# A change to a kernel

A Trainium2 kernel in raw Bass. Each change is traced through the code before it is run; then its result is given, and at the end why.

## The inputs

From the reference program:

~~~python
D_MODEL = 2048
BATCH = 1
SEQ = 256
DEPTH = 2
D_MIX = D_MODEL
EPS = 1e-6
SWA_HEAD_DIM = 64
SWA_HEADS = D_MIX // 2 // SWA_HEAD_DIM
SWA_KV_HEADS = 4
SWA_GROUP = SWA_HEADS // SWA_KV_HEADS
SWA_WIDTH = SWA_HEADS * SWA_HEAD_DIM
SWA_KV_WIDTH = SWA_KV_HEADS * SWA_HEAD_DIM
WINDOW = 128
ROT_DIM = SWA_HEAD_DIM // 4
ROPE_THETA = 500000.0
SG_WIDTH = D_MIX // 4
SG_GROUPS = 8
SG_GROUP_DIM = SG_WIDTH // SG_GROUPS
SG_CHUNK = 128
GLA_HEADS = 4
GLA_WIDTH = D_MIX // 4
GLA_DV = GLA_WIDTH // GLA_HEADS
GLA_DK = GLA_DV // 2
GLA_KEY_WIDTH = GLA_HEADS * GLA_DK
GLA_GATE_RANK = 16
GLA_GATE_TAU = 16.0
GLA_CHUNK = 64
IN_SIZES = (SWA_WIDTH, SWA_KV_WIDTH, SWA_KV_WIDTH,
            SG_WIDTH, SG_WIDTH,
            GLA_KEY_WIDTH, GLA_KEY_WIDTH, GLA_WIDTH,
            GLA_GATE_RANK,
            D_MIX)
IN_PROJ_WIDTH = SWA_WIDTH + 2 * SWA_KV_WIDTH + 2 * SG_WIDTH + 2 * GLA_KEY_WIDTH + GLA_WIDTH + GLA_GATE_RANK + D_MIX
CHUNK = 64
Q_BLOCK = 128
HA = 8
HB = 4
def setup_inputs(seed=0):
    out = dict(first_inputs(seed))
    for name, value in second_inputs(seed + 1).items():
        if name != "x":
            out[name + "_2"] = value
    return out
def setup_inputs(seed=0):
    import zlib
    import numpy as np
    out = dict(_drawn_inputs(seed))
    spreads = {}
    factors = {'swa_sinks': 7.861,
     'sg_ln_g': 6.328,
     'sg_ln_b': 8.0,
     'gla_b_gate': 3.141,
     'gla_norm_g': 2.973,
     'attn_norm_2': 3.655,
     'q_a_norm_2': 8.0,
     'kv_a_norm_2': 8.0,
     'lambda_q1_2': 7.929,
     'lambda_q2_2': 3.064,
     'lambda_k2_2': 3.648,
     'diff_subln_2': 5.616,
     'rel_bias_2': 7.268,
     'final_norm_2': 2.797}
    for name, (base, spread) in spreads.items():
        noise = np.random.default_rng([zlib.crc32(name.encode()), seed]).standard_normal(out[name].shape)
        drawn = base * np.exp(spread * noise) if base else spread * noise
        out[name] = __import__('jax').numpy.asarray(drawn.astype(out[name].dtype))
    for name, factor in factors.items():
        out[name] = (out[name] * factor).astype(out[name].dtype)
    return out
~~~

## The kernel

This version passes the check below. Parts that the changes do not touch are left out, as marked.

~~~python
# ... lines 1 to 4 stand in the diff
from concourse import mybir
F32 = mybir.dt.float32
F32R = mybir.dt.float32r
I32 = mybir.dt.int32
ACT = mybir.ActivationFunctionType
ALU = mybir.AluOpType
AX = mybir.AxisListType
P = 128
TOK = 2
D = 2048
KC = D // P
DEPTH = 2
# ... lines 17 to 23 left out
COLS = 512
LINE = 512
HD = 64
QH, KVH = 16, 4
C_Q, C_K, C_V, C_SU, C_SV, C_CQ, C_CK, C_CV, C_CG, C_Z = 0, 1024, 1280, 1536, 2048, 2560, 2816, 3072, 3584, 3600
# ... lines 29 to 31 left out
LEVELS = 7
# ... lines 33 to 44 left out
for _name, _n in (("ident", 128), ("inv_freq", HALF), ("ones", 128), ("swa", 256), ("chunk", 256), ("tril", 128),
# ... lines 46 to 50 left out
def constants():
# ... lines 52 to 60 left out
    put("swa", np.where((dist >= 0) & (dist < P), 0.0, -BIG))
# ... lines 62 to 73 left out
    for n in range(1, LEVELS + 1):
# ... lines 75 to 96 left out
def weight_products():
    for q in range(QUARTERS):
        yield f"in{'abcd'[q]}0", "w_in", 0, q * QC, QC, 0, C_Z, C_Z // 8
    yield "z0", "w_in", 0, 0, KC, C_Z, D, COLS
    yield "out0", "w_out", 0, 0, KC, 0, D, COLS
    rest = C_Z - 3 * COLS
    yield "in1", "w_in", 1, 0, KC, 0, 3 * COLS, COLS
    yield "rest1", "w_in", 1, 0, KC, 3 * COLS, rest, rest // 6
# ... lines 105 to 126 left out
def heads_apart(w, first):
    v = w.reshape(*w.shape[:2], HA, -1)
    return np.concatenate([part.reshape(*w.shape[:2], -1) for part in (v[..., :first], v[..., first:])], axis=2)
class Job:
# ... lines 131 to 141 left out
    def steps(self):
# ... lines 143 to 149 left out
def build(nc, io):
    ctx = ExitStack()
    with ctx:
        cursor = [(nc.sbuf_base + 63) // 64 * 64]
        made = {}
        def at(name, shape, dt, offset):
# ... lines 156 to 159 left out
        def sb(name, shape, dt=F32):
            t = at(name, shape, dt, cursor[0])
            cursor[0] += (4 * words(shape) + 31) // 32 * 32
            return t
        class Area:
            def __init__(self, start):
                self.start = self.end = start
            def __call__(self, name, shape, dt=F32):
                t = at(name, shape, dt, self.end)
# ... lines 169 to 192 left out
        w_lo = at("w_lo", [P, RAW_SLOTS, GROUP], F32R, cursor[0] - 4 * RAW_SLOTS * GROUP)
# ... lines 194 to 202 left out
        proj = A1("proj", [P, TOK, W1])
# ... lines 204 to 209 left out
        levels = A1("levels", [P, P + LEVELS * P // 2], I32)
        sgwT = at("sgwT", [P, SGG, P], F32, A1.end)
# ... lines 212 to 232 left out
        xn = proj[:, :, C_Z:C_Z + D]
        gate_row = proj[:, :, D:D + GROUP]
        gp = [proj[:, i // 2, D + i % 2 * COLS:D + (i % 2 + 1) * COLS] for i in range(4)]
        gate_out = nc.dram_tensor("gate_out", (DEPTH, D), F32, kind="Internal").ap()
        out_sb = proj
# ... lines 238 to 246 left out
        q_rope = at("q_rope", [P, TOK, HA, ROPE], F32, A2.end - 4 * 4 * COLS)
        probs2T = A2("probs2T", [P, 2, COLS])
        k_rope = at("k_rope", [P, TOK, 2, ROPE], F32, A2.end - 4 * 2 * COLS)
# ... lines 250 to 252 left out
        kaT2 = at("kaT2", [P, 4, 2 * P], F32, A2.end)
        kaT = A2("kaT", [P, HA, 2 * P])
        rt = at("rt", [P, 2, COLS], F32, A2.end)
# ... lines 256 to 272 left out
        assert A3.end <= hT_at + 2 * 4 * KC * 2 * P
        for area, end in ((A1, nc.sbuf_usable_end), (A2, nc.sbuf_usable_end), (A2m, nc.sbuf_usable_end),
                          (A1k, A1.end), (A2v, kv_at + 4 * 2 * HA * VA)):
            assert area.end <= end, (area.start, area.end, end)
        ps = ctx.enter_context(nc.psum_tensor("ps", [P, 8, COLS], F32))
# ... lines 278 to 280 left out
        class S:
            x_landed = sem("x_landed")
            const_landed = sem("const_landed")
            pinned_copied = sem("pinned_copied")
# ... lines 285 to 293 left out
            dve_evacuated = sem("dve_evacuated")
# ... lines 295 to 332 left out
            gelu_ready = sem("gelu_ready")
# ... lines 334 to 345 left out
        jobs = {}
# ... lines 347 to 358 left out
        def pace(total, steps):
            return [(s + 1) * total // steps - s * total // steps for s in range(steps)]
        def plan(*parts, mods=()):
            steps = []
            for job, times in parts:
                job.L, job.T = state["L"] + len(steps), state["T"]
                job.E = state[job.evac]
                n = job.tiles * len(job.groups)
                steps += [(job, q, times[q] if q < len(times) else 0) for q in range(n)]
                state["T"] += job.turns
                state[job.evac] += job.turns
                jobs[job.name] = job
                order.append(job)
            loaded = 0
            for step, (_, _, times) in enumerate(steps):
# ... lines 374 to 377 left out
                while loaded <= min(step + AHEAD, len(steps) - 1):
                    job, q, _ = steps[loaded]
                    i, j = job.steps()[q]
# ... lines 381 to 386 left out
            state["L"] += len(steps)
# ... lines 388 to 396 left out
        def product(name, lhs, **how):
            _, _, _, chunks, col0, ncols, width = shapes[name]
            return Job(name, io[f"w_{name}"], chunks, ncols, width, lhs, col0=col0, **how)
        parts = [(product(f"in{'abcd'[q]}0", hT, lhs0=q * QC, evac="dve" if q else "act", pinned=True),
                  pace(16, 13) if q < QUARTERS - 1 else pace(14, 16)) for q in range(QUARTERS)]
        parts += [(product("z0", hT), [1, 1] + pace(13, 12) + pace(13, 17)),
                  (product("out0", hT, evac="dve", tail=1), pace(32, 30))]
        parts += [(product("in1", hT, swept=True), [0] + pace(22, 16)),
                  (product("rest1", hT), pace(16, 48)),
                  (product("z1", hT), pace(16, 32)),
                  (product("out1", hT, evac="dve", tail=TAIL), ())]
        cT = (cT_hi, cT_lo)
        for l in range(DEPTH):
            parts += [(job, ()) for job in (
                product(f"c2{l}", hT), product(f"in2{l}", hT),
                product(f"uqn{l}", cT), product(f"uqr{l}", cT), product(f"ukn{l}", cT, lhs0=3),
                product(f"uv{l}", cT, lhs0=3), product(f"rest2{l}", hT),
                *[product(f"{name}{l}", hT, lhs0=k0, evac="dve") for name, k0 in (("oa", 0), ("ob", 8), ("oc", 12))],
                *[job for h in range(2) for job in (
                    product(f"up{l}{h}", hT, evac="dve", paired=h == 0),
                    product(f"down{l}{h}", (uT_hi, uT_lo), evac="dve", tail=TAIL if l == DEPTH - 1 and h else 0))])]
        plan(*parts, mods=mods)
        assert not mods
        def each_group(jobs_):
            for job in jobs_:
                for q, (i, j) in enumerate(job.steps()):
                    yield job, i, j, job.L + q
        lead_first, lead_at = {}, {}
        def lead(name, *steps, first=0, at=lead_at):
            for b, L in enumerate(steps):
                at.setdefault(L, []).append((jobs[name], first + b))
        def after(name, *steps):
            return [jobs[name].L + k for k in steps]
        for name in ("ina0", "in1", "c20"):
            lead(name, *after(name, 0), at=lead_first)
        lead("ina0", *after("ina0", 0), first=1)
        lead("in1", *after("in1", 0, 5, 8, 11, 14, 17, 20), first=1)
        lead("c20", *after("c20", 0, 1, 2, 3, 4, 5, 6), first=1)
        for q, name in enumerate(("inb0", "inc0", "ind0")):
            lead(name, *after(name, -2, -1), first=2 * q + 2)
        for l in range(DEPTH):
# ... lines 438 to 440 left out
            lead(f"ob{l}", *after(f"ob{l}", -4, -3), first=4)
            lead(f"oc{l}", *after(f"oc{l}", -4, -3), first=6)
            lead(f"up{l}0", *after(f"up{l}0", -4, -3, -2, -1, 0, 1, 2, 3))
        lead("c21", *after("c21", -8, -7, -6, -5, -4, -3, 3, 4))
        led = {job.name for at in (lead_first, lead_at) for steps in at.values() for job, _ in steps}
        y_at = {L: (l, k) for l in range(DEPTH) for k, L in enumerate(after(f"out{l}", -9, -5, 1))}
        ups = [jobs[f"up{l}{h}"] for l in range(DEPTH) for h in range(2)]
        up_at = {job.L + job.steps().index((i, len(job.groups) - 1)) + (1 if job.paired and i == 0 else 2): (job, i)
# ... lines 449 to 451 left out
        def ahead(jobs_):
            groups = list(each_group(jobs_))
            upto = 0
            for q, group in enumerate(groups):
                end = min(q + AHEAD + 1, len(groups))
                yield (*group, [(job, j, L) for job, i, j, L in groups[upto:end]])
                upto = end
        def take(steps, k):
            for _ in range(k):
                next(steps)
        def finish(steps):
            for _ in steps:
                pass
        def shares(weights):
            return [sum(weights[:k + 1]) / sum(weights) for k in range(len(weights))]
        class Walk:
            def __init__(self, *steps):
                self.steps, self.at = steps, 0
            def upto(self, L):
                while self.at < L:
                    for s_ in self.steps:
                        next(s_)
                    self.at += 1
            def follow(self, places, mixer):
                for q in places:
# ... lines 477 to 488 stand in the diff
            if job.swept and i == 2 or pinned(job, i):
                return 4 + t
            return 2 * ((job.T + i) % 2) + t
        jobs_tailed = [job.name for job in order if job.tail]
        def tile_multiplied(job, i):
            return job.L + job.steps().index((i, len(job.groups) - 1)) + 1
        block = ctx.enter_context(nc.Block())
        class Mixer:
            def __init__(self, heads, dv, scale, probs, probsT, halved=False):
                self.lags = [2] * DEPTH
                self.halved = halved
                self.heads, self.dv, self.scale, self.probs, self.probsT = heads, dv, scale, probs, probsT
                if halved:
                    self.groups = [(t, list(range(h + a, h + 2 * size, 2))) for t, size in ((0, 4), (1, 2))
                                   for h in range(0, heads, 2 * size) for a in range(2)]
                    return
                self.groups = [(t, list(range(h, h + size))) for t, size in ((0, 4), (1, 2)) for h in range(0, heads, size)]
            def e(self, g):
                t, hs = self.groups[g]
                width = (t + 1) * P + (1 if self is swa else 0)
                return self.probs[g % len(self.probs)][:, 0:len(hs) * width].rearrange("p (h k) -> p h k", h=len(hs))
            def slots(self, l):
                return (len(self.prep) + 1) // 2 + len(self.groups) + self.lags[l]
        def repeat(ap, times):
            return ap.unsqueeze(1).broadcast_to([ap.shape[0], times, ap.shape[-1]])
        def spread(ap, times):
            return ap.unsqueeze(2).broadcast_to([ap.shape[0], ap.shape[-1], times])
# ... lines 516 to 527 left out
        swa = Mixer(QH, HD, HD ** -0.5, (probs[:, 0], probs[:, 1], probs_more, probs_last), probsT, halved=True)
        swa.half_q = lambda h: q1T[:, h // 2]
        swa.half_k = lambda h: k1T[:, h // (QH // KVH)]
        swa.v = lambda h, kk: proj[:, kk, C_V + (h // 4) * HD:C_V + (h // 4 + 1) * HD]
        swa.prep = head_pairs(proj, C_Q, P, P, QH // 2, q1T)
        swa.prep += [([(0, P, flat(k1T[:, h:h + 2]))], [keys2[t][:, (h + a) * P:(h + a + 1) * P] for a in range(2) for t in range(TOK)])
                     for h in range(0, KVH, 2)]
        swa.masks = lambda t, hs: [(0, len(hs), repeat(K["swa"][:, (1 - t) * P:], len(hs)))]
        swa.out = lambda t, hs: proj[:, t, C_Q:C_Q + QH * HD].rearrange("p (h d) -> p h d", d=HD)[:, hs[0]:hs[-1] + 1:2]
# ... lines 537 to 541 left out
        mla.prep = ([([(0, P, flat(qrT[:, h:h + 2]))], [q_rope[:, t, 2 * (h + a):2 * (h + a) + 2].rearrange("p h d -> p (h d)")
# ... lines 543 to 552 left out
        dif.prep = head_pairs(proj2, C_QB, P, P, 4, qaT)
        dif.prep += [([(0, P, flat(kaT2[:, h:h + 2]))], [proj2[:, t, C_KB + (h + a) * P:C_KB + (h + a + 1) * P]
# ... lines 555 to 560 left out
        chk.scores = lambda t, hs: own(chk, t, hs)
        chk.v = lambda h, kk: proj2[:, kk, C_VC + h * P:C_VC + (h + 1) * P]
        chk.prep = head_pairs(proj2, C_QC, P, P, 4, qaT) + head_pairs(proj2, C_KC, P, P, 4, kaT)
        chk.masks = lambda t, hs: [(0, len(hs), bias_c[:, hs[0]:hs[0] + len(hs), (1 - t) * P:])]
        chk.out = lambda t, hs: proj2[:, t, C_QC + hs[0] * P:C_QC + (hs[-1] + 1) * P].rearrange("p (h d) -> p h d", d=P)
        def halves_of(v, lev):
            b = v.rearrange("p k (b n) -> p (k b) n", n=2 ** lev)
            return b[:, :, 0:2 ** lev // 2], b[:, :, 2 ** lev // 2:]
        def early(v, lev, all_of_it=False):
            if lev > LEVELS:
                return v[:, :, 0:P]
            return v if all_of_it else halves_of(v, lev)[0]
# ... lines 573 to 586 stand in the diff
        def rows_value(block, l, part=None):
# ... lines 588 to 595 stand in the diff
        def places(l, at):
            return [jobs[f"rest2{l}"].L + q for q in at]
        def rstd_value(l, k):
            return 11 + 4 * l + k + 1
        def x_complete(eng, l, half):
            if half == 1:
                eng.wait_ge(S.dve_evacuated, jobs[f"oc{l}"].E + 4)
            elif l:
                eng.wait_ge(S.dve_evacuated, jobs[f"down{l - 1}1"].E + 4)
            else:
                eng.wait_ge(S.x_ready, 4 * DEPTH)
        @block.sync
# ... lines 608 to 626 left out
        def _(pool):
            n = Tally()
            def rsqrt(cnt, at=0):
                pool.wait_ge(S.var_ready, n(S.var_ready))
                pool.tensor_tensor(stat[:, 8 + at:8 + at + cnt], stat[:, at:at + cnt], minus_half[:, 0:cnt], ALU.pow
# ... lines 632 to 636 left out
            pool.wait_ge(S.group_multiplied, jobs["ind0"].L)
# ... lines 638 to 643 left out
            for l in range(DEPTH):
# ... lines 645 to 652 left out
                pool.wait_ge(S.neg_max_ready, len(swa.groups) * l + 1)
# ... lines 654 to 672 left out
            pool.wait_ge(S.group_multiplied, jobs["down11"].L)
# ... lines 674 to 677 left out
        def _(act):
# ... lines 679 to 690 left out
            def evacuate(job, i):
                act.wait_ge(S.group_multiplied, tile_multiplied(job, i))
                kind, l = job.kind, job.layer
                if kind == "ina":
                    for t in range(TOK):
                        c = i * job.width
                        a = act.activation(proj[:, t, c:c + job.width], ps[:, bank(job, i, t), 0:job.width], ACT.Copy)
                    a.then_inc(S.act_evacuated, 1)
                    return
                if kind in ("in", "rest"):
                    c0, c1 = job.col0 + i * job.width, job.col0 + (i + 1) * job.width
                    pieces = [(max(c0, a), min(c1, b), g) for a, b, g in ((0, C_SU, False), (C_SU, C_CQ, True), (C_CQ, C_Z, False))
                              if max(c0, a) < min(c1, b)]
                    pieces = [(t, *piece) for t in range(TOK) for piece in pieces]
                    for k, (t, a, b, g) in enumerate(pieces):
                        ins = act.activation(proj[:, t, a:b], ps[:, bank(job, i, t), a - c0:b - c0],
                                             ACT.Gelu_apprx_tanh if g else ACT.Copy)
# ... lines 708 to 716 left out
                for t in range(TOK):
# ... lines 718 to 720 left out
                    if kind == "z":
                        dst, f = proj[:, t, c:c + job.width], ACT.Silu
# ... lines 723 to 770 left out
            def squares_of(job, i, junk):
                act.wait_ge(S.dve_evacuated, job.E + i + 1)
# ... lines 773 to 810 left out
            def wide():
                prev = None
                for job, i, j, L, splits in ahead(order):
# ... lines 814 to 829 left out
                    last = len(job.groups) - 1
                    if prev and (j == min(5 if job.kind == "c2" else 1, last) or job.swept):
# ... lines 832 to 838 left out
                    if j == last:
# ... lines 840 to 852 left out
            def attention(m, l):
                for i, (parts, sources) in enumerate(m.prep):
                    parts_copy(parts, len(sources) * P)
                    if i % 2 or i == len(m.prep) - 1:
                        yield
                if m.halved:
                    for s in range(0, len(m.groups) + 2, 2):
                        for g in (s - 2, s - 1) if s else ():
                            bank_copy(m.probsT[:, g % 2])
                        for g in (s, s + 1) if s < len(m.groups) else ():
                            exponentials(m, g)
                        yield
                        yield
                    return
                for s in range(len(m.groups) + m.lags[l]):
                    g = s - m.lags[l] + 1
                    if 0 <= g < len(m.groups):
                        bank_copy(m.probsT[:, g % 2])
                    if s < len(m.groups):
                        exponentials(m, s)
                    yield
# ... lines 874 to 883 left out
            def gla(l):
# ... lines 885 to 887 left out
                bank_copy(gk[:].rearrange("p k n -> p (k n)"))
                act.wait_ge(S.gla_logits, l + 1)
                link(act.activation(f(gle[:, 0]), f(gle[:, 0]), ACT.Exp, scale=-1.0))
                act.activation(f(gle[:, 0]), f(gle[:, 0]), ACT.Ln, bias=K["ones"][:, 0:1]).then_inc(S.gla_ln, 1)
                yield
                yield
                for lev in range(1, LEVELS + 2):
                    act.wait_ge(S.gla_dist, n(S.gla_dist))
                    if lev >= 3:
                        act.wait_ge(S.gla_scaled, l * (LEVELS + 1) + lev - 2)
                    act.activation(f(glf[:, lev % 2]), f(gle[:, lev % 2]), ACT.Exp, scale=-1.0 / 16).then_inc(S.gla_factor, 1)
                    yield
# ... lines 900 to 920 stand in the diff
                    yield
                yield from gla(l)
            def mla_steps(l):
                act.wait_ge(S.lam_in, l + 1)
                act.activation(stat[:, 48:50], stat[:, 48:50], ACT.Exp).then_inc(S.lam_exp, 1)
                yield
                yield
                yield from attention(mla, l)
            def dif_steps(l):
                yield from attention(dif, l)
                yield
                yield
            def chk_steps(l):
                yield
                yield from attention(chk, l)
# ... lines 936 to 940 left out
            act.wait_ge(S.x_landed, 16)
            walk = Walk(wide())
            for l in range(DEPTH):
                walk.upto(jobs["in1"].L if l else 0)
                if l == 0:
                    for i in range(D // COLS):
                        square_sums(i, x, probs[:, 0, 0:COLS])
                    act.wait_ge(S.rstd_ready, 1)
                    for i in range(D // COLS):
                        for t in range(TOK):
                            k = slice(i * COLS, (i + 1) * COLS)
                            a = act.activation(xn[:, t, k], x[:, t, k], ACT.Copy, scale=stat[:, 8 + t:9 + t])
# ... lines 953 to 960 stand in the diff
                walk.upto(jobs[f"out{l}"].L + 6)
                act.wait_ge(S.gate_written, 16 * (l + 1))
                act.dma_start(gate_row, gate_out[l].partition_broadcast(P).rearrange("p (t n) -> p t n", t=TOK)
                              ).then_inc(S.gate_landed, 16)
            walk.upto(jobs["c20"].L)
            act.wait_ge(S.small_landed, 16 * 6)
            for l in range(DEPTH):
                c2, oc_, up = (jobs[name] for name in (f"c2{l}", f"oc{l}", f"up{l}0"))
                walk.upto(c2.L + 2)
                if l == 0:
                    for i in range(D // COLS):
                        walk.upto(c2.L + 7 + i)
                        act.wait_ge(S.x_ready, 4 * (DEPTH - 1) + i + 1)
                        square_sums(i, x, probs2[:, 0])
                else:
                    squares_of(jobs[f"down{l - 1}1"], 3, probs2[:, 0])
                walk.upto(c2.L + 18)
                act.wait_ge(S.act_step, n.so_far(S.act_step))
                act.wait_ge(S.act_evacuated, c2.E + 2)
# ... lines 980 to 983 left out
                walk.follow(places(l, MLA_AT), mla_steps(l))
                walk.follow(places(l, DIF_AT), dif_steps(l))
                walk.follow(places(l, CHK_AT), chk_steps(l))
                for i in range(D // COLS):
                    walk.upto(up.L + 2 + i)
                    squares_of(oc_, i, kv[:, 1, 0:COLS])
            walk.upto(state["L"])
# ... lines 991 to 996 left out
        def _(dve):
# ... lines 998 to 1015 left out
            def tail(job, t):
# ... lines 1017 to 1021 left out
                if job.kind == "out":
# ... lines 1023 to 1031 left out
                    if t:
                        scaled_sum(job, i, 1).then_inc(S.dve_evacuated, 1)
                        dve.wait_ge(S.dve_evacuated, job.E + i + 1)
                    else:
                        dve.wait_ge(S.dve_evacuated, job.E + i)
# ... lines 1037 to 1050 left out
                dve.wait_ge(S.dve_evacuated, job.E + i)
# ... lines 1052 to 1069 left out
            def square_u(job, i):
                dve.wait_ge(S.u_copied, up_tiles(job, i))
                b, v = bank(job, i, 0), u[:, i % 2]
                dve.tensor_tensor(v, ps[:, b:b + 2, 0:2 * P], v, ALU.add).then_inc(S.dve_evacuated, 1)
                dve.wait_ge(S.dve_evacuated, job.E + i + 1)
# ... lines 1075 to 1079 left out
            def evacuate(job, i):
                dve.wait_ge(S.group_multiplied, tile_multiplied(job, i))
                if job.E + i:
                    dve.wait_ge(S.dve_evacuated, job.E + i)
                if job.kind == "out":
# ... lines 1085 to 1088 left out
                    a.then_inc(S.dve_evacuated, 1)
                    return
                if job.kind in ("inb", "inc", "ind"):
                    if job.kind == "inb":
                        dve.wait_ge(S.act_evacuated, jobs["ina0"].E + i + 1)
                    v, b = proj[:, :, i * job.width:(i + 1) * job.width], bank(job, i, 0)
                    dve.tensor_tensor(v, v, ps[:, b:b + TOK, 0:job.width], ALU.add).then_inc(S.dve_evacuated, 1)
# ... lines 1096 to 1104 left out
                a.then_inc(S.dve_evacuated, 1)
# ... lines 1106 to 1140 left out
            def y_part(l, k):
                at0, c, w = ((0, C_Q, 1024), (1024, C_SU, COLS), (1536, C_CV, COLS))[k]
                y = proj[:, :, C_Z + at0:C_Z + at0 + w]
                dve.wait_ge(S.act_evacuated, jobs[f"z{l}"].E + k + 2)
                dve.tensor_tensor(y, y, proj[:, :, c:c + w], ALU.mult).then_inc(S.y_ready, 1)
            def wide():
                prev = None
                for job, i, j, L, splits in ahead(order):
# ... lines 1149 to 1164 left out
                    last = len(job.groups) - 1
                    if prev and (j == (0 if prev[0].kind in ("ob", "oc") else min(2 if job.kind == "out" else 1, last)) or job.swept):
# ... lines 1167 to 1172 left out
                    if j == last:
# ... lines 1174 to 1179 left out
            def final_columns(i, t):
                dve.wait_ge(S.rows_landed, 16 * (ROWS1 * DEPTH + ROWS2 * DEPTH + 1))
                dve.wait_ge(S.dve_evacuated, jobs["down11"].E + i + 1)
# ... lines 1183 to 1214 left out
                dve.tensor_tensor(out_at(0, half), a, b, ALU.subtract)
                return dve.tensor_tensor(out_at(half, 2 * half), c, d, ALU.add)
            def attention(m, l, meanwhile=()):
                meanwhile = iter(meanwhile)
                for i in range((len(m.prep) + 1) // 2):
                    if i and not m.halved:
                        next(meanwhile, None)
                    yield
                if not m.halved:
                    finish(meanwhile)
                if m.halved:
                    for s_ in range(0, len(m.groups) + 2, 2):
# ... lines 1227 to 1238 stand in the diff
                    if s_ < len(m.groups):
                        softmax(m, l, s_)
                    if s_ >= m.lags[l]:
                        out(m, s_ - m.lags[l])
                    yield
            def softmax(m, l, g):
                t, hs = m.groups[g]
                nk, nh, r = (t + 1) * P, len(hs), g % 4
                b = dve_bank()
                s = ps[:, b].rearrange("p (h k) -> p h k", h=nh)
                e = m.e(g)
                if m is swa:
# ... lines 1251 to 1259 left out
            def out(m, g):
# ... lines 1261 to 1266 left out
                drained(dve.tensor_tensor(m.out(t, hs), o, spread(rec, m.dv), ALU.mult))
            def differences(g):
                t, hs = dif.groups[g]
                nh, r = len(hs), g % 4
                first, second = (ps[:, dve_bank(), 0:nh * P].rearrange("p (h d) -> p h d", h=nh) for _ in range(2))
# ... lines 1272 to 1274 left out
                drained(dve.tensor_tensor(o, first, spread(srec[:, r, 0:nh], P), ALU.mult))
# ... lines 1276 to 1279 left out
            def rotation1(l):
                if l:
                    dve.wait_ge(S.act_evacuated, jobs[f"in{l}"].E + 3)
                else:
                    dve.wait_ge(S.dve_evacuated, jobs["ind0"].E + 3)
                heads = QH + KVH
                tmp = [v.rearrange("p (h n) -> p h n", h=heads) for v in rotation_tmp]
                for t in range(TOK):
                    qk = proj[:, t, 0:heads * HD].rearrange("p (h d) -> p h d", d=HD)
# ... lines 1289 to 1292 left out
                for t in range(TOK):
                    k = proj[:, t, C_K:C_V].rearrange("p (h d) -> p h d", d=HD).unsqueeze(2).broadcast_to([P, KVH, 2, HD])
# ... lines 1295 to 1297 left out
            def spatial_norm(l):
                v = proj[:, :, C_SV:C_SV + COLS]
                if l:
                    dve.wait_ge(S.act_evacuated, jobs[f"rest{l}"].E + 3)
                else:
                    dve.wait_ge(S.gelu_ready, 1)
# ... lines 1304 to 1324 left out
            def spatial(l):
                if l:
                    norm = spatial_norm(l)
                    next(norm)
                    yield
                    next(norm)
                    spatial_mask(l)
                    yield
                    finish(norm)
# ... lines 1334 to 1336 left out
                for half in range(2):
                    b = dve_bank()
                    for j in range(4):
                        g = 4 * half + j
                        u = proj[:, :, C_SU + g * SGD:C_SU + (g + 1) * SGD]
# ... lines 1342 to 1347 left out
            def dist(lev):
                e = gle[:, lev % 2]
                if lev <= LEVELS:
# ... lines 1351 to 1359 left out
            def scaled(lev):
                q, e, o = gq[:], glf[:, lev % 2], qlev[:, lev % 2]
                if lev <= LEVELS:
# ... lines 1363 to 1372 left out
            def consume(lev):
                if lev > LEVELS:
# ... lines 1375 to 1389 left out
            def gla(l):
# ... lines 1391 to 1410 left out
                for lev in range(1, LEVELS + 2):
                    dve.wait_ge(S.gla_factor, n(S.gla_factor))
                    scaled(lev)
                    if lev + 2 <= LEVELS + 1:
# ... lines 1415 to 1418 left out
                consume(LEVELS + 1)
# ... lines 1420 to 1428 left out
                for t in range(TOK):
                    y = proj[:, t, C_CV:C_CV + COLS].rearrange("p (h d) -> p h d", h=GH)
                    link(dve.tensor_tensor(y, oc[:, t * COLS:(t + 1) * COLS].rearrange("p (h d) -> p h d", h=GH),
                                           spread(stat[:, 8 + 4 * t:12 + 4 * t], GDV), ALU.mult))
                    link(dve.tensor_tensor(y, y, repeat(gnorm[:, l], GH), ALU.mult))
                yield
            def mixers1(l):
                if l:
                    yield from rotation1(l)
                    yield
                else:
                    dve.wait_ge(S.small_landed, 16 * 6)
                    yield
                yield from attention(swa, l, () if l else spatial_norm(l))
                yield from spatial(l)
                yield from gla(l)
            def mla_steps(l):
                dve.wait_ge(S.rows_landed, rows_value(2, l, "first"))
                link(dve.tensor_tensor(lamt[:], lam4[:, 0:2], lam4[:, 2:4], ALU.mult))
                dve.tensor_reduce(stat[:, 48:50], lamt[:], AX.X, ALU.add).then_inc(S.lam_in, 1)
                dve.wait_ge(S.act_evacuated, jobs[f"uv{l}"].E + 2)
# ... lines 1450 to 1464 left out
                yield from attention(mla, l)
            def dif_steps(l, lam_init):
                yield from attention(dif, l)
                dve.wait_ge(S.act_evacuated, jobs[f"rest2{l}"].E + 5)
# ... lines 1469 to 1477 left out
                for t in range(TOK):
                    link(dve.tensor_tensor(yd[t], yd[t], spread(stat[:, 8 + 4 * t:12 + 4 * t], P), ALU.mult))
# ... lines 1480 to 1482 left out
            def chk_steps(l):
# ... lines 1484 to 1486 left out
                yield from attention(chk, l)
# ... lines 1488 to 1514 left out
            link(dve.memset(mod_part[:].rearrange("p l k h -> p (l k h)"), 0.0))
            for m in mods_first[0:4:2]:
                mod_pair(*m)
            x_variance()
            for m in mods_first[4::2]:
                mod_pair(*m)
            walk = Walk(wide())
            for l in range(DEPTH):
                o = jobs[f"out{l}"]
                if l:
                    dve.wait_ge(S.squares_ready, n(S.squares_ready, 2))
                    token_variance(1, 2)
# ... lines 1527 to 1539 stand in the diff
                link(dve.tensor_tensor(gcol[:], mod_part[:, l, g, 0], mod_part[:, l, g, 1], ALU.add))
                link(dve.tensor_tensor(gcol[:], gcol[:], cols1[:, l, 48:64], ALU.add))
                dve.tensor_tensor(gcol[:], gcol[:], cols1[:, l, 74:90], ALU.mult).then_inc(S.gate_ready, 1)
                walk.upto(o.L + 32)
                if l:
                    walk.upto(jobs["c20"].L + 1)
                    update_tiles(l, (2, 3))
                dve.wait_ge(S.x_ready, 4 * (l + 1))
            for l in range(DEPTH):
                lam_init = 0.8 - 0.6 * math.exp(-0.3 * l)
                c2, up = jobs[f"c2{l}"], jobs[f"up{l}0"]
                walk.upto(c2.L + (2 if l else 11))
                x_variance()
                walk.upto(c2.L + 18)
                dve.wait_ge(S.squares_ready, n(S.squares_ready, 4))
                variance([(4, 6, C_CKV), (6, 8, C_KR - C_CKV)])
                walk.upto(c2.L + 19)
# ... lines 1557 to 1560 left out
                walk.follow(places(l, MLA_AT), mla_steps(l))
# ... lines 1562 to 1565 left out
                walk.follow(places(l, DIF_AT), dif_steps(l, lam_init))
                walk.follow(places(l, CHK_AT), chk_steps(l))
                walk.upto(up.L + 6)
                x_variance()
                walk.upto(up.L + 12)
                rstd()
                dve.tensor_tensor(stat[:, 56:58], stat[:, 8:10], stat[:, 8:10], ALU.mult).then_inc(S.rstd_squared, 1)
            walk.upto(state["L"])
        @block.tensor
        def _(pe):
# ... lines 1576 to 1593 left out
            def multiply(job, i, j, L, led_to):
# ... lines 1595 to 1597 left out
                elif j == 0 and T >= 2 and not pinned(job, i):
                    before = next(b for b in order if b.T <= T - 2 < b.T + b.turns)
                    if before.kind == "out":
                        pe.wait_ge(S.out_squared, TOK * (before.layer * before.tiles + T - 2 - before.T + 1))
                    pe.wait_ge(S.act_evacuated if before.evac == "act" else S.dve_evacuated,
                               before.E + T - 2 - before.T + 1)
                if job.kind == "up":
                    high_turned(job, i, j, L, led_to)
                    q = L - job.L
                    if q % 2 or job.paired and q == 0:
                        for back in (1, 0) if q > 1 or not job.paired else (0,):
                            i_, j_ = job.steps()[q - back]
# ... lines 1610 to 1690 left out
            def lead_chunk(job, c, t):
# ... lines 1692 to 1696 left out
                if job.kind == "out":
                    return proj[:, t, C_Z + c * P:C_Z + (c + 1) * P]
# ... lines 1699 to 1719 left out
            def turn(job, b):
# ... lines 1721 to 1727 left out
                elif kind in ("c2", "up"):
                    last = jobs[f"down{l - 1}1" if kind == "c2" else f"oc{l}"]
                    pe.wait_ge(S.dve_evacuated, last.E + b // 2 + 1)
# ... lines 1731 to 1744 left out
                    for job_, b in (*lead_first.get(L, ()), *lead_at.get(L, ())):
                        turn(job_, b)
                    if opening:
                        busy(4)
                    elif L == 0:
                        busy_until(job)
                    yield
            def products():
                for job, i, j, L in each_group(order):
                    leads = 2 if job.kind == "up" else 1
                    led_to = (n(S.lhs_hi, leads), n(S.lhs_ready, leads)) if job.name in led and i == 0 else None
                    multiply(job, i, j, L, led_to)
# ... lines 1757 to 1776 stand in the diff
            def attention(m, l):
                for i, (_, sources) in enumerate(m.prep):
                    if m is mla and i == m.roped:
                        pe.wait_ge(S.rotated, n(S.rotated))
                    transposes(sources)
                    prepared = n.so_far(S.act_bank_filled)
                    if i % 2 or i == len(m.prep) - 1:
                        yield
                if m.halved:
# ... lines 1786 to 1791 stand in the diff
                            pe.wait_ge(S.probs_ready, n(S.probs_ready))
                            turn_probs(m, g)
                        copied = n.so_far(S.act_bank_filled)
                        yield
                        for g in (s - 2, s - 1) if s else ():
                            pe.wait_ge(S.act_bank_drained, copied - 1 + g % 2)
                            times_values(m, g)
                        yield
                    return
                for s in range(len(m.groups) + m.lags[l]):
                    if s < len(m.groups):
                        t, hs = m.groups[s]
                        nk = (t + 1) * P
                        if s == 0:
                            pe.wait_ge(S.act_bank_drained, prepared)
                        b = dve_bank()
                        o = ps[:, b, 0:len(hs) * nk].rearrange("p (h k) -> p h k", k=nk)
                        for j, w, q, k, first, last in m.scores(t, hs):
                            mm = pe.matmul(o[:, j:j + w], q, k, start=first, stop=last)
                        mm.then_inc(S.dve_bank_filled, 1)
                    copied = n.so_far(S.act_bank_filled)
                    g = s - m.lags[l] + 1
                    if 0 <= g < len(m.groups):
                        pe.wait_ge(S.probs_ready, n(S.probs_ready))
                        turn_probs(m, g)
                    g = s - m.lags[l]
                    if g >= 0:
                        pe.wait_ge(S.act_bank_drained, copied)
                        times_values(m, g)
                    yield
# ... lines 1822 to 1846 left out
            def spatial(l):
                for _ in range(spatial_slots(l) - 1):
# ... lines 1849 to 1852 left out
                for half in range(2):
                    b = dve_bank()
                    for j in range(4):
                        g = 4 * half + j
                        mm = pe.matmul(ps[:, b, j * P:(j + 1) * P].rearrange("p (n c) -> p n c", n=TOK), sgwT[:, g],
                                       proj[:, :, C_SV + g * SGD:C_SV + (g + 1) * SGD], start=True, stop=True)
                    mm.then_inc(S.dve_bank_filled, 1)
                yield
            def gla(l):
                if l:
                    pe.wait_ge(S.act_evacuated, jobs[f"rest{l}"].E + 6)
                else:
                    pe.wait_ge(S.dve_evacuated, jobs["ind0"].E + 7)
                transposes([proj[:, t, C_CG:C_CG + RANK] for t in range(TOK)], RANK)
                transposes([proj[:, t, C_CQ + kt * P:C_CQ + (kt + 1) * P] for kt in range(2) for t in range(TOK)])
# ... lines 1868 to 1870 left out
                transposes([proj[:, t, C_CK + kt * P:C_CK + (kt + 1) * P] for kt in range(2) for t in range(TOK)])
# ... lines 1872 to 1878 left out
                def level(lev):
# ... lines 1880 to 1891 left out
                    tiles, width = (TOK, P // 2) if lev <= LEVELS else (1, P)
                    for t in range(tiles):
                        for kt in range(2):
                            at = (t * 2 + kt) * 2 * width
                            mm = pe.matmul(ps[:, b, at:at + 2 * width].rearrange("p (v n) -> p v n", v=2),
# ... lines 1897 to 1904 left out
                for lev in range(1, LEVELS + 2):
# ... lines 1906 to 1908 left out
                for t in range(TOK):
                    b = dve_bank()
                    terms = [(0, 0)] if t == 0 else [(1, 1), (2, 0)]
                    for h in range(GH):
                        for a, (i, sv) in enumerate(terms):
                            mm = pe.matmul(ps[:, b, h * P:(h + 1) * P], pairs[:, i, h * P:(h + 1) * P],
                                           proj[:, sv, C_CV + h * P:C_CV + (h + 1) * P],
                                           start=a == 0, stop=a == len(terms) - 1)
                    mm.then_inc(S.dve_bank_filled, 1)
                yield
                yield
            def mixers1(l):
                yield
                if l:
# ... lines 1923 to 1929 stand in the diff
                yield from gla(l)
            def mla_steps(l):
                yield
                yield
                pe.wait_ge(S.act_evacuated, jobs[f"uv{l}"].E + 2)
                yield from attention(mla, l)
            def dif_steps(l):
                pe.wait_ge(S.act_evacuated, jobs[f"rest2{l}"].E + 2)
                yield from attention(dif, l)
                yield
                yield
            def chk_steps(l):
                pe.wait_ge(S.act_evacuated, jobs[f"rest2{l}"].E + 5)
                yield
# ... lines 1944 to 1950 stand in the diff
                place(places(l, CHK_AT), chk_steps(l))
            walk.upto(state["L"])
_INPUTS = ("x", "swa_sinks", "sg_ln_g", "sg_ln_b", "gla_w_gate_up", "gla_norm_g", "diff_subln_2", "final_norm_2")
def gate_columns(v):
    return v.reshape(v.shape[0], P, KC).transpose(1, 0, 2)
def columns(v):
    return v.reshape(v.shape[0], -1, P).transpose(2, 0, 1)
def kernel(**inputs):
    import concourse.bacc as bacc
    from concourse.bass_utils import run_bass_kernel_spmd as run
    a = {k: np.asarray(v) for k, v in inputs.items()}
    a["w_uq_2"], a["w_ukv_2"] = (heads_apart(a[k], NOPE) for k in ("w_uq_2", "w_ukv_2"))
# ... lines 1963 to 1987 left out
~~~

## The check

Each version is built for the chip and then run in the instruction-level simulator with its race detector on. The run must end, and the outputs must be finite and agree with the reference within bounds. A version can fail by a data race, a semaphore race, a deadlock, NaN or inf, wrong values, a read of memory that it has not written, or a refusal by the build. The simulator fills memory that was never written with NaN and refuses most reads of bytes that still belong to an earlier tile.

## Change 1, to the kernel above

~~~diff
--- before.py
+++ after.py
@@ -1,4 +1,5 @@
 from contextlib import ExitStack
+import itertools
 import math
 import numpy as np
 import concourse.bass as bass
@@ -477,12 +478,6 @@
                     self.upto(q + 1)
                     next(mixer)
                 finish(mixer)
-            def spread(self, first, last, mixer, slots):
-                self.upto(first)
-                for share in shares(slots):
-                    self.upto(first + int((last - first) * share))
-                    next(mixer)
-                finish(mixer)
         def pinned(job, i):
             return job.pinned and i == job.turns
         def bank(job, i, t):
@@ -573,14 +568,6 @@
         GLA_SLOTS = 3 + LEVELS + 1 + 3
         def spatial_slots(l):
             return 4 if l else 2
-        SWA_PREP = (len(swa.prep) + 1) // 2
-        def mix1_slots(l):
-            if l:
-                return [0.4, 0.8] + [1] * (swa.slots(l) + spatial_slots(l) + GLA_SLOTS)
-            local = [0.3] + [0.6] * SWA_PREP + [0.5] * (swa.slots(l) - SWA_PREP) + [0.8, 1.2]
-            linear = [0.7, 1, 3.2, 0.4] + [1.6] * LEVELS + [1, 2, 1.5]
-            assert len(linear) == GLA_SLOTS
-            return local + linear
         FINAL = 768
         ROWS1 = 1
         ROWS2 = 4
@@ -588,8 +575,14 @@
             if block == 1:
                 return 16 * ROWS1 * (l + 1)
             return 16 * (ROWS1 * DEPTH + ROWS2 * l + (2 if part == "first" else ROWS2))
-        def mix1(l):
-            return jobs["z0" if l == 0 else "rest1"].L + 2, jobs[f"z{l}"].L + 31, mix1_slots(l)
+        SLIDING_AT = ([-2, -2, -1, 0, 1, 2, 3, 4, 5, 6, 7, 8, 9, 10, 11, 12, 13, 13],
+                      [2, 2, 6, 7, 8, 10, 12, 14, 16, 18, 20, 22, 24, 26, 28, 30, 32, 34, 36])
+        SPATIAL_AT = ([13, 14], [37, 38, 40, 42])
+        LINEAR_AT = ([14, 15, 17, 18, 20, 21, 23, 24, 26, 27, 28, 29, 30, 31],
+                     [44, 46, 48, 51, 53, 55, 57, 59, 61, 64, 67, 70, 73, 76])
+        def first_places(l):
+            L = jobs[f"rest{l}" if l else "z0"].L
+            return [L + q for q in SLIDING_AT[l] + SPATIAL_AT[l] + LINEAR_AT[l]]
         MLA_AT = [1, 2, 6, 7, 8, 10, 12, 14, 16, 18, 20, 22]
         DIF_AT = [24, 25, 26, 28, 30, 32, 34, 36, 38, 40, 42, 43]
         CHK_AT = [44, 45, 46, 47, 49, 51, 53, 55]
@@ -900,21 +893,25 @@
                 for _ in range(3):
                     yield
             def mixers1(l):
+                yield
+                if l:
+                    yield
+                local = attention(swa, l)
+                next(local)
+                yield
+                next(local)
                 if l == 0:
                     d = jobs["ind0"]
+                    act.wait_ge(S.dve_evacuated, d.E + 6)
+                    u = proj[:, :, C_SU:C_CQ]
+                    act.activation(u, u, ACT.Gelu_apprx_tanh).then_inc(S.gelu_ready, 1)
+                yield
+                next(local)
+                if l == 0:
                     act.wait_ge(S.group_multiplied, d.L + d.tiles * len(d.groups))
                     for t in range(TOK):
                         a = act.activation(proj[:, t, d.turns * d.width:C_Z], ps[:, bank(d, d.turns, t), 0:d.width], ACT.Copy)
                     a.then_inc(S.pinned_copied, 1)
-                yield
-                if l:
-                    yield
-                local = attention(swa, l)
-                next(local)
-                if l == 0:
-                    act.wait_ge(S.dve_evacuated, d.E + 6)
-                    u = proj[:, :, C_SU:C_CQ]
-                    act.activation(u, u, ACT.Gelu_apprx_tanh).then_inc(S.gelu_ready, 1)
                 yield
                 yield from local
                 for _ in range(spatial_slots(l)):
@@ -953,8 +950,7 @@
                         a.then_inc(S.xn_ready, 1)
                 else:
                     x_squares(1)
-                first, last, slots = mix1(l)
-                walk.spread(first, last, mixers1(l), slots)
+                walk.follow(first_places(l), mixers1(l))
                 walk.upto(jobs[f"out{l}"].L + 3)
                 act.wait_ge(S.gate_ready, l + 1)
                 act.dma_start(gate_out[l].rearrange("(p k) -> p k", p=P), gcol[:]).then_inc(S.gate_written, 16)
@@ -1227,12 +1223,12 @@
                         for g in (s_, s_ + 1) if s_ < len(m.groups) else ():
                             softmax(m, l, g)
                         yield
-                        next(meanwhile, None)
                         if s_ and m is dif:
                             differences(s_ - 2)
                         elif s_:
                             out(m, s_ - 2)
                             out(m, s_ - 1)
+                        next(meanwhile, None)
                         yield
                     return
                 for s_ in range(len(m.groups) + m.lags[l]):
@@ -1527,13 +1523,12 @@
                     rstd()
                     normed(1)
                 else:
-                    walk.upto(jobs["ind0"].L + 11)
+                    walk.upto(jobs["ind0"].L + 9)
                     rotation = rotation1(l)
                     next(rotation)
-                    walk.upto(jobs["ind0"].L + 13)
+                    walk.upto(jobs["ind0"].L + 11)
                     finish(rotation)
-                first, last, slots = mix1(l)
-                walk.spread(first, last, mixers1(l), slots)
+                walk.follow(first_places(l), mixers1(l))
                 walk.upto(o.L + 1)
                 g = slice(2 * KC, 3 * KC)
                 dve.wait_ge(S.group_read, mod_at[l, 3 * KC - 1, 1] + 1)
@@ -1757,20 +1752,11 @@
                     yield
             fill, product = fills(), products()
             walk = Walk(fill, product)
-            def spread(first, last, mixer, slots):
-                walk.upto(first)
-                for share in shares(slots):
-                    more = first + int((last - first) * share) - walk.at
-                    take(fill, more)
-                    next(mixer)
-                    take(product, more)
-                    walk.at += more
-                finish(mixer)
             def place(at, mixer):
-                for q in at:
+                for q, steps in itertools.groupby(at):
                     walk.upto(q)
                     take(fill, 1)
-                    next(mixer)
+                    take(mixer, len(list(steps)))
                     take(product, 1)
                     walk.at += 1
                 finish(mixer)
@@ -1786,6 +1772,7 @@
                     for s in range(0, len(m.groups) + 2, 2):
                         if s == 0:
                             pe.wait_ge(S.act_bank_drained, prepared)
+                            pe.wait_ge(S.pinned_copied, 1)
                         if s < len(m.groups):
                             half_scores(m, s)
                         for g in (s - 2, s - 1) if s else ():
@@ -1923,7 +1910,6 @@
                     yield
                 if l == 0:
                     pe.wait_ge(S.small_landed, 16 * 6)
-                    pe.wait_ge(S.pinned_copied, 1)
                 pe.wait_ge(S.rotated, n(S.rotated))
                 yield from attention(swa, l)
                 yield from spatial(l)
@@ -1944,7 +1930,7 @@
                 yield from attention(chk, l)
             pe.wait_ge(S.const_landed, 48)
             for l in range(DEPTH):
-                spread(*mix1(l)[:2], mixers1(l), mix1(l)[2])
+                place(first_places(l), mixers1(l))
             for l in range(DEPTH):
                 place(places(l, MLA_AT), mla_steps(l))
                 place(places(l, DIF_AT), dif_steps(l))
~~~

### Trace

1. The diff, in order.
- `import itertools` is added. `Walk.spread`, `SWA_PREP`, `mix1_slots` and `mix1` go.
- `SLIDING_AT`, `SPATIAL_AT`, `LINEAR_AT` and `first_places(l)` give fixed places, counted from `z0` (layer 0) or `rest1` (layer 1).
- ACT `mixers1`: the GELU moves to after the second `next(local)`, and the copy of PSUM banks `4 + t` (`pinned_copied`) to after the third.
- ACT, DVE: `walk.follow(first_places(l), ...)`.
- DVE halved attention: `next(meanwhile, None)` moves behind `out`.
- DVE layer 0 rotation: places 11 and 13 of `ind0` become 9 and 11.
- PE: `spread` goes, and `place` groups equal places with `groupby`.
- PE: the `pinned_copied` wait moves from before the transposes to before the first `half_scores`.

2. Does the number of places match the yields? `SLIDING_AT[0]` has 18 entries, `SPATIAL_AT[0]` 2 and `LINEAR_AT[0]` 14, giving 34. Layer 1 has 19 + 4 + 14 = 37. `swa.groups` has 4 groups for t=0 and 8 for t=1, so 12; six prep entries give 3 slots, and `slots` is 3 + 12 + 2 = 17. The removed lists were 1 + 17 + 2 + 14 = 34 and 2 + 17 + 4 + 14 = 37. Halved attention yields 3 + 7·2 = 17 on each engine. ACT takes three of those with `next(local)`, each followed by a `yield`, and the other 14 with `yield from local`. No `StopIteration` appears from the printed lines.

3. Rotation, layer 0. `ind0` has 8 tiles of 450 columns and 2 groups each (`pace(14, 16)`), so steps 0 to 15. DVE evacuates tile i at the next tile's j=1, which is step 2(i+1)+1: tile 2 at step 7. `walk.upto(ind0.L + 9)` issues steps 0 to 8, so the wait for `jobs["ind0"].E + 3` follows its own increment. The columns 0 to 1279 lie in tiles 0 to 2 (up to 1350). Step 7 closes this.

4. GELU, layer 0. ACT index 2 sits at q = -1 (`ind0` step 15) and waits for `d.E + 6`. Tile 5 (2250 to 2699) is evacuated by DVE at step 13, before DVE's first slot. `C_SU:C_CQ` ends at 2560, so it is covered. DVE's first `next(meanwhile)` is at index 5, after `softmax` of groups 0 and 1; it needs `gelu_ready`, which ACT issues at index 2. The order has no cycle.

5. Pinned banks. ACT index 3 (q = 0) waits `group_multiplied` at `d.L + 16`, which is `z0.L`. PE reaches place 0 only after `walk.upto(z0.L)`, so step 15 has been multiplied. ACT's third prep copy needs PE's index 3 transposes, which do not wait for `pinned_copied`. At PE index 4 the new wait finds ACT's index 3 increment. This closes as to deadlock. Whether the transposes now issued early could land in banks 4 and 5 depends on the ACT bank rotation, whose lines are left out. The PSUM guidance would make an overlap there a real hazard, but no printed line shows one.

6. Repeated places. On PE, q = -2 takes two mixer steps, 13 takes three, 14 takes two. On ACT and DVE `upto(q + 1)` does nothing on the repeat. Each engine still passes the slots in the same order, so grouping adds no dependency by itself.

7. Layer 1, first trips. Indices 0 and 1 are at q = 2: PE only yields, DVE runs `rotation1(1)`. That waits for `jobs["in1"].E + 3`; ACT evacuates the last swept tile at `rest1` step 1 (j = 1), before its own slot at q = 2. PE index 2 at q = 6 waits for `rotated`. This holds.

8. Layer 1, middle. Spatial starts at index 19, q = 37. `spatial_norm` waits for `rest1.E + 3`. `rest1` has 2064 columns in 6 tiles of 344. `gate_row` holds 2048 values in two rows of `GROUP`, so `GROUP` is 1024, a group holds two chunks of 344, and a tile has 8 groups; `pace(16, 48)` agrees with 48 steps. Tile 2 is multiplied after step 23 and evacuated at ACT step 25. 37 is late enough.

9. Layer 1, linear mixer. Index 23 is the first entry of `LINEAR_AT[1]`, 44. Which `rest1` tiles does it need? PE's `gla` begins, with no yield before it, with `pe.wait_ge(S.act_evacuated, jobs[f"rest{l}"].E + 6)`, then transposes `proj[:, t, C_CG:C_CG + RANK]`. `C_CG` is 3584; tile 5 covers 1536 + 5·344 = 3256 up to 3600. So the sixth evacuation is the one of the last tile.

10. When does that evacuation come? `tile_multiplied` for tile 5 is `rest1.L + 48`, and ACT's `evacuate` begins with `act.wait_ge(S.group_multiplied, tile_multiplied(job, i))`. It is issued at the next job's j = 1, `rest1.L + 49`. In `place`, PE does `walk.upto(rest1.L + 44)`, which multiplies steps 0 to 43: tiles 0 to 4 and four of tile 5's eight groups. Then comes `take(fill, 1)`, and then the mixer step with its wait. Steps 44 to 47 stand behind that wait on PE's own queue.

11. Can another increment meet the wait? `E` advances by `job.turns`, and the same numbers guard PSUM reuse (`before.E + T - 2 - before.T + 1`), so they count evacuations one for one. Only five `rest1` evacuations can occur before step 47 is multiplied. ACT is also held: at index 23 it does `upto(rest1.L + 45)` and then its mixer, whose copies follow PE's transposes, while the evacuation is in its wide step 49. PE waits for ACT, ACT waits for PE.

12. Did the removed schedule avoid it? The old shares put index 23 at 23.2 / 36.2 of 77 places, `int(49.35)` = 49, so `rest1.L + 51`: after all 48 products and after ACT's step 49. An extra hidden yield in PE's `spatial` would move the wait only to 46, still before step 48. The new places 44 and 46 lie inside `rest1`. Layer 0 has no such trouble: its linear part starts at `z0.L + 14`, after all of `ind0`.

13. Weighing. The schedule of layer 0 closes on its printed lines, the unseen bank numbers aside. In layer 1 the wait for the last `rest1` tile precedes, in PE's program order, the matmuls that make that tile. This holds on every schedule, so the forecast is a hang in layer 1's linear mixer.

Verdict before the run: it deadlocks (chance of passing: 6 in 100).

### Result

The version deadlocked.

~~~text
DeadlockException: Deadlock detected!
simulate(): machine quiescent with 19 timeline(s) still parked — deadlock:
  core 0 I-15382: parked on SemWait { wait: SyncWait { sync_type: semaphore, id: 121, ant_name: Some("act_evacuated"), wait_mode: sem_ge_imm, wait_value: Some(20), wait_reg: None }, receive_overhead_ns: 12 }
  core 0 I-2522: parked on SemWait { wait: SyncWait { sync_type: semaphore, id: 133, ant_name: Some("var_ready"), wait_mode: sem_ge_imm, wait_value: Some(9), wait_reg: None }, receive_overhead_ns: 35 }
  core 0 I-3694: parked on SemWait { wait: SyncWait { sync_type: semaphore, id: 123, ant_name: Some("act_bank_filled"), wait_mode: sem_ge_imm, wait_value: Some(64), wait_reg: None }, receive_overhead_ns: 8 }
  core 0 I-879: parked on SemWait { wait: SyncWait { sync_type: semaphore, id: 120, ant_name: Some("group_multiplied"), wait_mode: sem_ge_imm, wait_value: Some(197), wait_reg: None }, receive_overhead_ns: 0 }
  core 0 I-8807: parked on SemWait { wait: SyncWait { sync_type: semaphore, id: 118, ant_name: Some("hi_ready"), wait_mode: sem_ge_imm, wait_value: Some(200), wait_reg: None }, receive_overhead_ns: 7 }
[cut]
~~~

## Trying a fix

Steps 9 to 11 found it. `act_evacuated` 20 is `rest1.E` + 6 (7 + 4 + 3 + 6); `group_multiplied` 197 is the step at place 44, since `rest1.L` is 152. The repair must put `LINEAR_AT[1]` at 49 or later, after `rest1`'s products and ACT's evacuating step.

~~~diff
--- before.py
+++ after.py
@@ -580,5 +580,5 @@
         SPATIAL_AT = ([13, 14], [37, 38, 40, 42])
         LINEAR_AT = ([14, 15, 17, 18, 20, 21, 23, 24, 26, 27, 28, 29, 30, 31],
-                     [44, 46, 48, 51, 53, 55, 57, 59, 61, 64, 67, 70, 73, 76])
+                     [50, 52, 54, 56, 58, 60, 62, 64, 66, 68, 70, 72, 74, 76])
         def first_places(l):
             L = jobs[f"rest{l}" if l else "z0"].L
~~~

At 50 PE has multiplied all 48 `rest1` steps and two of `z1`, and ACT passes step 49, which evacuates the last tile, before its own mixer slot. The list keeps 14 entries and ends at 76, before the last gating part at 81. The risk is an unseen wait among the left-out weight splits and `out1` leads, or a later fault that the hang hid. The common slot order on all engines weighs for a pass. Chance of passing: 84 in 100.

The patched version passed the check.

The run confirms that moving the linear places of layer 1 cures the hang and that the check finds no second fault behind it; the patched version was not run on a chip. It gives up the overlap of the linear mixer with steps 44 to 47 of `rest1`, and the change's wider gaps at the end. Place 49 would do by the printed lines, so 50 leaves one step spare; 49 was not run.

## Why change 1 failed

A wait may not precede, in its own engine's stream, work that its increment needs, directly or through another engine: here the increment is ACT's, and it needs PE's steps 44 to 47. The rule comes from the code: each engine issues its own list in order. A chip would hang too, by the same program order; not run. In the passing kernel before the change, PE's products had reached `rest1.L + 49` at this slot.

The trace in hindsight. The forecast was right, and steps 9 to 11 decided it.

One number in step 12 is wrong for PE: "so `rest1.L + 51`". The old PE `spread` ran `next(mixer)` before `take(product, more)`, so the products had reached only the previous slot: 22.2 / 36.2 of 77 is 47.2, hence `rest1.L + 49`. That still follows all 48 products, so the conclusion stands; 51 holds for ACT and the fills.

Step 5 left the ACT bank rotation open because its lines are not printed. The patched version keeps that order, and the simulator accepted it; that settles nothing about the chip.

To carry over. When mixer slots are moved to fixed places among a product's steps, compare each place whose slot waits for a tile's evacuation with the step that finishes that tile on the waiting engine's own stream, and with the later step at which the other engine evacuates it.
